# A change to a kernel

A Trainium2 kernel in Tile. Each change is traced through the code before it is run; then its result is given, and at the end why.

## The inputs

From the reference program:

~~~python
D_MODEL = 1024
BATCH = 1
SEQ = 256
DEPTH = 1
D_MIX = D_MODEL
HEAD_DIM = 64
NSA_HEADS = 8
NSA_KV_HEADS = 2
NSA_WIDTH = NSA_HEADS * HEAD_DIM
KV_W = NSA_KV_HEADS * HEAD_DIM
CONV_GROUPS = 8
CONV_WIDTH = D_MIX - NSA_WIDTH
CONV_K = 3
CMP_BLK = 32
CMP_STRIDE = 16
SEL_BLK = 64
SEL_TOPN = 8
WINDOW = 512
Q_BLK = 64
FORCE_SCORE = 1e4
REL_BUCKETS = 32
REL_MAX_DIST = 128
PEER_HEADS = 8
PEER_NKEYS = 128
PEER_EXPERTS = PEER_NKEYS * PEER_NKEYS
PEER_QDIM = 128
PEER_TOPK = 16
PEER_CHUNK = 128
EPS = 1e-6
IN_SIZES = (NSA_WIDTH, KV_W, KV_W, KV_W, KV_W, KV_W, KV_W, NSA_HEADS * 3,
            CONV_WIDTH, CONV_WIDTH, CONV_WIDTH)
IN_COLS = sum(IN_SIZES)
SPLIT_POINTS = tuple(int(v) for v in np.cumsum(IN_SIZES)[:-1])
ATT_HEADS = 8
ATT_HEAD_DIM = 128
ATT_WIDTH = ATT_HEADS * ATT_HEAD_DIM
MOBA_BLOCK = 256
MOBA_TOPK = 3
Q_CHUNK = 128
ROPE_THETA = 500000.0
ROPE_DIM = ATT_HEAD_DIM // 4
GDN_HEADS = 8
GDN_KDIM = 128
GDN_VDIM = 128
GDN_KWIDTH = GDN_HEADS * GDN_KDIM
def setup_inputs(seed=0):
    out = dict(first_inputs(seed))
    for name, value in second_inputs(seed + 1).items():
        if name != "x":
            out[name + "_2"] = value
    return out
def setup_inputs(seed=0):
    import zlib
    import numpy as np
    out = dict(_drawn_inputs(seed))
    spreads = {}
    factors = {'ln_ffn_g': 2.837, 'cmp_pe_k': 8.0, 'norm_attn_g': 3.153, 'norm_conv_g': 3.226}
    for name, (base, spread) in spreads.items():
        noise = np.random.default_rng([zlib.crc32(name.encode()), seed]).standard_normal(out[name].shape)
        drawn = base * np.exp(spread * noise) if base else spread * noise
        out[name] = __import__('jax').numpy.asarray(drawn.astype(out[name].dtype))
    for name, factor in factors.items():
        out[name] = (out[name] * factor).astype(out[name].dtype)
    return out
~~~

## The kernel

This version passes the check below. Parts that the changes do not touch are left out, as marked.

~~~python
import numpy as np
from contextlib import ExitStack
import concourse.bass as bass
import concourse.tile as tile
from concourse import mybir
from concourse._compat import with_exitstack
F32 = mybir.dt.float32
F32R = mybir.dt.float32r
F16 = mybir.dt.float16
I32 = mybir.dt.int32
U32 = mybir.dt.uint32
AF = mybir.ActivationFunctionType
ALU = mybir.AluOpType
AX = mybir.AxisListType
PSUM = bass.MemoryType.PSUM
# ... lines 16 to 19 left out
        self.eng, self.pool, self.order, self.n, self.tag = eng, pool, order, ahead, tag
# ... lines 21 to 36 left out
        self.eng = nc.vector
# ... lines 38 to 56 left out
class Robin:
    def __init__(self, width):
        self.active, self.queue, self.width = [], [], width
    def add(self, gen):
        self.queue.append(gen)
# ... lines 62 to 70 left out
    def drain(self):
        while self.step():
            pass
# ... lines 74 to 80 left out
def tile_block(ctx, tc, a, VEC, out):
    nc = tc.nc
    V, S, P, T = nc.vector, nc.scalar, nc.gpsimd, nc.tensor
    ctx.enter_context(tc.manual_schedule())
    const = ctx.enter_context(tc.tile_pool(reuse_waits="tile", name="const", bufs=1))
    raw = ctx.enter_context(tc.tile_pool(reuse_waits="tile", name="raw", bufs=4))
    spl = ctx.enter_context(tc.tile_pool(reuse_waits="tile", name="spl", bufs=3))
    act = ctx.enter_context(tc.tile_pool(reuse_waits="tile", name="act", bufs=1))
    mmp = ctx.enter_context(tc.tile_pool(reuse_waits="tile", name="mmp", bufs=2, space=PSUM))
    xT = act.tile([128, 8, 256], F32, name="xT")
    vec = const.tile([128, a["vec"].shape[1]], F32, name="vec")
    blobs = {"vec": vec}
    def vc(name, i=0, n=None):
        b, o, w = VEC[name]
        return blobs[b][:, o + i:o + i + (w - i if n is None else n)]
    cn = vc
    ones = const.tile([128, 128], F32, name="ones")
    epst = const.tile([128, 1], F32, name="epst")
    V.memset(ones, 1.0)
    V.memset(epst, EPS)
    hH = act.tile([128, 8, 256], F32R, name="hH")
    hL = act.tile([128, 8, 256], F32R, name="hL")
    modT = const.tile([128, 48], F32, name="modT")
    w1 = Loads(nc.sync, raw, [a["w1"][i] for i in range(a["w1"].shape[0])], 4, "raw")
    ws = Splits(nc, w1, spl, 2)
    ph1 = ExitStack()
    nsa = ph1.enter_context(tc.tile_pool(reuse_waits="tile", name="nsa", bufs=1))
    n2 = ph1.enter_context(tc.tile_pool(reuse_waits="tile", name="n2", bufs=2))
    mp = ExitStack()
    modp = mp.enter_context(tc.tile_pool(reuse_waits="tile", name="modp", bufs=1))
    modr = mp.enter_context(tc.tile_pool(reuse_waits="tile", name="modr", bufs=4))
# ... lines 112 to 121 left out
    def rstd_bc(parts, n, name, pool=n2):
        ps = mmp.tile([128, 256], F32, tag="mm", name="ss")
# ... lines 124 to 126 left out
        S.activation(r, ps, AF.Sqrt, bias=epst, scale=1.0 / n)
# ... lines 128 to 144 left out
    bias = nsa.tile([128, 8, 256], F32, name="bias")
# ... lines 146 to 155 left out
        V.tensor_scalar(t, src, scale, shift, op0=ALU.mult, op1=ALU.add)
# ... lines 157 to 163 left out
        for _ in range(min(n, len(pending))):
            mod_col(m2.next(), pending.pop(0))
            m2.fill()
    def unit_T():
        H, L = ws.next()
        ps = mmp.tile([128, 256], F32, tag="mm", name="pj")
        split3(nc, ps, [((H[:, 128 * k:128 * k + 128], L[:, 128 * k:128 * k + 128]), (hH[:, k], hL[:, k])) for k in range(8)])
        return ps
# ... lines 172 to 182 left out
    px = ph1.enter_context(tc.tile_pool(reuse_waits="tile", name="px", bufs=2, space=PSUM))
    def proj():
# ... lines 185 to 190 left out
        ps = [px.tile([128, 256], F32, tag=t, name="pv", bufs=1) for t in ("s1", "s0")]
        for u in range(2):
            H, L = ws.next()
            for tt in range(2):
                s = slice(128 * tt, 128 * tt + 128)
                for kk in range(4):
                    k = 4 * u + kk
                    cs = slice(256 * kk, 256 * kk + 256)
# ... lines 199 to 202 left out
        for tt in range(2):
# ... lines 204 to 206 left out
        for tt in range(2):
            pt = px.tile([128, 24], F32, tag="t", name="pg")
# ... lines 209 to 232 left out
    def compress():
        for i, (w2, pe) in enumerate((("wk2", "pek"), ("wv2", "pev"))):
            blk = n2.tile([128, 32, 15], F32, tag="blk", name="blk")
            src = kcT[:, i]
# ... lines 237 to 264 left out
    def cmp_attn():
        for tt in range(2):
# ... lines 267 to 274 left out
            for g in range(2):
                V.tensor_tensor(e[:, 4 * g:4 * g + 4], ps[g], vc("cbias", 128 * tt + 64 * g, 64).rearrange("p (h n) -> p h n", h=4), op=ALU.add)
            V.tensor_reduce(m, e, axis=AX.X, op=ALU.max)
            V.tensor_tensor(e, e, m.to_broadcast([128, 8, 16]), op=ALU.subtract)
            S.activation(e, e, AF.Exp)
            yield
            V.tensor_reduce(m, e, axis=AX.X, op=ALU.add)
            V.reciprocal(m, m)
            V.scalar_tensor_tensor(m, gN[:, tt].rearrange("p (h b) -> p h b", b=3)[:, :, 0:1], cn("rowm")[:, tt:tt + 1], m, ALU.mult, ALU.mult)
            V.tensor_tensor(e, e, m.to_broadcast([128, 8, 16]), op=ALU.mult)
            pt = px.tile([128, 128], F32, tag="t", name="ct")
            T.transpose(pt, e.rearrange("p h n -> p (h n)"), cn("ident"))
            yield
            S.copy(PcT[:, tt], pt)
    ops = {}
    def head(h):
# ... lines 291 to 295 left out
        T.matmul(s1, lhsT=qT[p0:p0 + 64, m, 128:256], rhs=ks, start=True, stop=True)
        T.matmul(s0, lhsT=qT[p0:p0 + 64, m, 0:128], rhs=ks.rearrange("p (b k) -> p b k", b=2)[:, :, 0:128], start=True, stop=True)
# ... lines 298 to 302 left out
        for b in range(2):
            V.tensor_tensor_reduce(e0[:, b], s0[:, 128 * b:128 * b + 128], bias[:, h, 128:256], 1.0, NEG, ALU.add, ALU.max, mx[:, b:b + 1])
            V.tensor_tensor_reduce(e1[:, b], s1[:, 256 * b:256 * b + 256], bias[:, h], 1.0, NEG, ALU.add, ALU.max, mx[:, 2 + b:3 + b])
        V.tensor_scalar(mx, mx, -1.0, None, op0=ALU.mult)
        yield
        for b in range(2):
            S.activation(e0[:, b], e0[:, b], AF.Exp, bias=mx[:, b:b + 1], accum_out=sm[:, b:b + 1])
            S.activation(e1[:, b], e1[:, b], AF.Exp, bias=mx[:, 2 + b:3 + b], accum_out=sm[:, 2 + b:3 + b])
        yield
        V.reciprocal(sm, sm)
# ... lines 313 to 319 left out
        for b in range(2):
            T.transpose(t0[:, b, 0:128], e0[:, b], cn("ident"))
            T.transpose(t0[:, b, 128:256], e1[:, b, 0:128], cn("ident"))
            T.transpose(t1[:, b], e1[:, b, 128:256], cn("ident"))
# ... lines 324 to 326 left out
        S.copy(p0t, t0)
# ... lines 328 to 333 left out
        for b in range(2):
            vs = lambda kt: vN[:, kt, 128 * b + 64 * g:128 * b + 64 * g + 64]
            last = (b == 1 and g == 1)
            T.matmul(o[p0:p0 + 64], lhsT=vs(0), rhs=p0t[:, b], start=False, stop=False, skip_group_check=True)
            T.matmul(o[p0:p0 + 64, 128:256], lhsT=vs(1), rhs=p1t[:, b], start=False, stop=last, skip_group_check=True)
        yield
        if g == 1:
            S.copy(oa[:, m], ops.pop(m))
# ... lines 342 to 360 left out
    rr.drain()
    V.tensor_tensor(modT[:, 16:48], modT[:, 16:48], vc("bmod", 16, 32), op=ALU.add)
    V.scalar_tensor_tensor(A2, modT[:, 32:40], 1.0, vc("lnffn"), ALU.add, ALU.mult)
    for half, src in ((1, oc), (0, oa)):
        sqm = n2.tile([128, 4, 256], F32, tag="sqm", name="sqm")
        S.activation(sqm, src, AF.Square)
        r = rstd_bc([sqm[:, k] for k in range(4)], 512, "rs")
        for k in range(4):
            t = n2.tile([128, 256], F32, tag="aff", name="aff")
            kk = 4 * half + k
            V.scalar_tensor_tensor(t, src[:, k], vc("nmix", kk, 1), r, ALU.mult, ALU.mult)
            S.copy(hH[:, kk], t)
            V.tensor_tensor(hL[:, kk], t, hH[:, kk].bitcast(F32), op=ALU.subtract)
    sq2 = nsa.tile([128, 8, 256], F32, tag="sq", name="sq2")
    for k in range(8):
        V.scalar_tensor_tensor(xT[:, k], unit_T(), modT[:, 16 + k:17 + k], xT[:, k], ALU.mult, ALU.add)
        S.activation(sq2[:, k], xT[:, k], AF.Square)
    rs2 = rstd_bc([sq2[:, k] for k in range(8)], 1024, "rs")
    for k in range(8):
        t = n2.tile([128, 256], F32, tag="aff", name="aff")
        t2 = n2.tile([128, 256], F32, tag="aff2", name="aff2")
        V.scalar_tensor_tensor(t, xT[:, k], A2[:, k:k + 1], rs2, ALU.mult, ALU.mult)
        V.tensor_scalar(t2, t, modT[:, 24 + k:25 + k], None, op0=ALU.add)
        S.copy(hH[:, k], t2)
        V.tensor_tensor(hL[:, k], t2, hH[:, k].bitcast(F32), op=ALU.subtract)
# ... lines 386 to 389 left out
    HALF = 64
# ... lines 391 to 393 left out
    NC = SEG[8] + 8
    pe_ = ExitStack()
    ou = ExitStack()
    pk_p = pe_.enter_context(tc.tile_pool(reuse_waits="tile", name="pk_p", bufs=1))
    actp = pe_.enter_context(tc.tile_pool(reuse_waits="tile", name="actp", bufs=NA + 2))
    wp = pe_.enter_context(tc.tile_pool(reuse_waits="tile", name="wp", bufs=2))
    gps = pe_.enter_context(tc.tile_pool(reuse_waits="tile", name="gps", bufs=2, space=PSUM))
    G = pk_p.tile([128, HALF, 256], F32, name="G")
# ... lines 402 to 404 left out
    V.tensor_copy(iota2, cn("iota").unsqueeze(2).to_broadcast([128, 128, 2]))
    ro = ExitStack()
    rp1 = ro.enter_context(tc.tile_pool(reuse_waits="tile", name="rp1", bufs=1))
    rp2 = ro.enter_context(tc.tile_pool(reuse_waits="tile", name="rp2", bufs=2))
    rps = ro.enter_context(tc.tile_pool(reuse_waits="tile", name="rps", bufs=1, space=PSUM))
    pk = [actp.tile([128, 2, 128], F32, tag="act", name="pk") for _ in range(4)]
    qp = [actp.tile([128, 256], F32, tag="act", name="qp") for _ in range(8)]
# ... lines 412 to 416 left out
    for half in range(2):
        j0 = half * HALF
        seq += [("u", j0 + j) for j in range(NA)]
        seq.append(("g", half))
        for j in range(HALF):
            seq.append(("v", j0 + j))
            if NA + j < HALF:
# ... lines 424 to 426 left out
    for h in range(8):
        S.copy(qp[h], unit_T())
    ul.fill()
    scs = {}
    def scores(tt):
        ts_ = slice(128 * tt, 128 * tt + 128)
# ... lines 433 to 439 left out
    def routing(tt):
        ts_ = slice(128 * tt, 128 * tt + 128)
# ... lines 442 to 460 left out
        cs = rp1.tile([128, 8, NC], F32, tag="cs", name="cs")
        ce = rp1.tile([128, 8, NC], F32, tag="ce", name="ce")
        for dst, src in ((cs, v16), (ce, xf)):
            for i in range(8):
                n = NA_SEG[i]
                V.tensor_tensor(dst[:, :, SEG[i]:SEG[i] + n], src[:, :, 1, 0:n], src[:, :, 0, i:i + 1].to_broadcast([128, 8, n]), op=ALU.add)
            V.tensor_tensor(dst[:, :, SEG[8]:NC], src[:, :, 0, 8:16], src[:, :, 1, 0:1].to_broadcast([128, 8, 8]), op=ALU.add)
# ... lines 468 to 471 left out
        for h in range(8):
            wk = rp2.tile([128, NC], F32, tag="wk", name="wk")
            a8, b8 = tv[:, h, 0:8], tv[:, h, 8:16]
            V.max(a8, cs[:, h])
            V.max_index(tx[:, h, 0:8], a8, cs[:, h])
            V.match_replace(wk, a8, cs[:, h], NEG)
# ... lines 478 to 483 left out
        V.tensor_tensor(gt, tv, tv[:, :, 0:1].to_broadcast([128, 8, 16]), op=ALU.subtract)
        S.activation(gt, gt, AF.Exp)
        yield 0.8
        ev = rp1.tile([128, 8, 16], F32, tag="ev", name="ev")
        for h in range(8):
            eq = rp2.tile([128, 16, NC], F32, tag="eq", name="eq")
            V.tensor_tensor(eq, cn("iota")[:, 0:NC].unsqueeze(1).to_broadcast([128, 16, NC]),
                            txf[:, h].unsqueeze(2).to_broadcast([128, 16, NC]), op=ALU.is_equal)
            P.tensor_tensor(eq, eq, ce[:, h].unsqueeze(1).to_broadcast([128, 16, NC]), op=ALU.mult)
# ... lines 493 to 496 left out
        V.tensor_reduce(sm, gt, axis=AX.X, op=ALU.add)
        V.reciprocal(sm, sm)
        V.tensor_tensor(gt, gt, sm.to_broadcast([128, 8, 16]), op=ALU.mult)
# ... lines 500 to 503 left out
        T.transpose(pe, ev.rearrange("p h k -> p (h k)"), cn("ident"))
        T.transpose(pg, gt.rearrange("p h k -> p (h k)"), cn("ident"))
# ... lines 506 to 512 left out
        r1 = rp1.tile([128, 128], F32, tag="r1", name="r1")
        V.tensor_scalar(r1, pg, GS, None, op0=ALU.mult)
        V.tensor_copy(gB[:, 0, ts_], r1)
        V.tensor_tensor(gB[:, 1, ts_], r1, gB[:, 0, ts_], op=ALU.subtract)
        yield 1.8
    def gates(half, tt):
        prev = None
        for b in range(16):
            t0 = 128 * tt + 8 * b
            A8 = wp.tile([128, 4, 128, 2], F16, tag="A8", name="A8")
            B8 = wp.tile([128, 4, HALF, 2], F16, tag="B8", name="B8")
            Bk = wp.tile([128, 2, 4, HALF, 2], F16, tag="Bk", name="Bk")
# ... lines 525 to 527 left out
            V.tensor_tensor(B8, iota2[:, HALF * half:HALF * half + HALF].unsqueeze(1).to_broadcast([128, 4, HALF, 2]), bc(iT[:, 1], HALF), op=ALU.is_equal)
            for k in range(2):
                V.tensor_tensor(Bk[:, k], B8, bc(gB[:, k], HALF), op=ALU.mult)
            ps = gps.tile([128, 8, HALF], F32, tag="g", name="gp")
# ... lines 532 to 534 left out
            if prev is not None:
                S.activation(G[:, :, prev[1]:prev[1] + 8], prev[0].rearrange("p t j -> p j t"), AF.Copy, scale=1.0 / GS)
            prev = (ps, t0)
            yield 1.9
        S.activation(G[:, :, prev[1]:prev[1] + 8], prev[0].rearrange("p t j -> p j t"), AF.Copy, scale=1.0 / GS)
    def aux0():
        scores(0)
        yield 0.5
        for tt in range(2):
            yield from routing(tt)
            yield from gates(0, tt)
    def aux1():
        for tt in range(2):
            yield from gates(1, tt)
    acts, wts = {}, {}
    def gated(j):
        w = wp2.tile([128, 256], F32, tag="w", name="w")
        V.tensor_tensor(w, acts.pop(j), G[:, j % HALF], op=ALU.mult)
        return w
    def parts(j, w):
        wh = wp2.tile([128, 256], F32R, tag="whh", name="whh")
        wl = wp2.tile([128, 256], F32R, tag="wll", name="wll")
        S.copy(wh, w)
        V.tensor_tensor(wl, w, wh.bitcast(F32), op=ALU.subtract)
        wts[j] = (wh, wl)
    aux = aux0()
    credit = 0.0
    for kind, j in seq:
        if kind == "u":
            us.eng = P if aux is not None else V
            H, L = us.next()
            ps = mmp.tile([128, 256], F32, tag="mm", name="au")
            split3(nc, ps, [((H[:, 128 * k:128 * k + 128], L[:, 128 * k:128 * k + 128]), (hH[:, k], hL[:, k])) for k in range(8)])
# ... lines 568 to 570 left out
            if aux is not None:
                credit += 2.75
                while credit > 0:
                    cost = next(aux, None)
                    if cost is None:
                        break
                    credit -= cost
        elif kind == "g":
            for _ in aux:
                pass
            if j == 0:
                ro.close()
                wp2 = pe_.enter_context(tc.tile_pool(reuse_waits="tile", name="wp2", bufs=2))
                outp = ou.enter_context(tc.tile_pool(reuse_waits="tile", name="outp", bufs=1, space=PSUM, side="right"))
                po = [outp.tile([128, 2, 256], F32, name=f"po{i}") for i in range(4)]
            aux = None
        else:
# ... lines 588 to 597 stand in the diff
                ks = slice(128 * k, 128 * k + 128)
                T.matmul(o, lhsT=H[:, ks], rhs=wh, start=(first and k % 2 == 0), stop=False, skip_group_check=True)
                T.matmul(o, lhsT=H[:, ks], rhs=wl, start=False, stop=False, skip_group_check=True)
                T.matmul(o, lhsT=L[:, ks], rhs=wh, start=False, stop=last, skip_group_check=True)
            if j == HALF - 1:
                aux = aux1()
# ... lines 604 to 612 stand in the diff
    blk2 = b2.tile([128, a["blk2"].shape[1]], F32, name="blk2")
    blobs["blk2"] = blk2
    nc.gpsimd.dma_start(blk2, a["blk2"])
    w2l = Loads(nc.sync, raw, [a["w2"][i] for i in range(a["w2"].shape[0])], 4, "raw")
    ws = Splits(nc, w2l, spl, 2)
# ... lines 618 to 626 stand in the diff
        V.scalar_tensor_tensor(xT[:, k], po[k // 2][:, k % 2], modT[:, 40 + k:41 + k], xT[:, k], ALU.mult, ALU.add)
        q1 = nmp.tile([128, 256], F32, tag="q1", name="q1")
        q2 = nmp.tile([128, 256], F32, tag="q2", name="q2")
        S.activation(q2, xT[:, k], AF.Square, scale=vc("lnfin", k, 1))
        S.activation(q1, xT[:, k], AF.Square)
        T.matmul(sB, lhsT=ones, rhs=q2, start=(k == 0), stop=(k == 7))
        T.matmul(sA, lhsT=ones, rhs=q1, start=(k == 0), stop=(k == 7))
    ou.close()
    qs = ctx.enter_context(tc.tile_pool(reuse_waits="tile", name="qs", bufs=2, space=PSUM))
    r1 = b2.tile([128, 256], F32, name="r1")
    r12 = nmp.tile([128, 256], F32, tag="r12", name="r12", bufs=1)
    V.tensor_scalar(r12, sA, EPS, 1024.0 * EPS * EPS, op0=ALU.mult, op1=ALU.add)
# ... lines 639 to 644 stand in the diff
        V.scalar_tensor_tensor(t, xT[:, k], wpre[:, k:k + 1], r12, ALU.mult, ALU.mult)
# ... lines 646 to 658 stand in the diff
    MA = b2.tile([128, 8, 2, 384], F32, name="MA")
    se = ExitStack()
    sep = se.enter_context(tc.tile_pool(reuse_waits="tile", name="sep", bufs=1))
    sel = sep.tile([128, 24, 128], F32R, name="sel")
    RH = sep.tile([128, 256], F32R, name="RH")
    RL = sep.tile([128, 256], F32R, name="RL")
    V.memset(R, 0.0)
    for i, r0 in enumerate((0, 32, 64)):
        P.tensor_copy(sel[:, 8 * i:8 * i + 8], cn("ident")[:, r0:r0 + 8].unsqueeze(2).to_broadcast([128, 8, 128]))
    dsc = ctx.enter_context(tc.tile_pool(name="dsc", bufs=1, space=bass.MemoryType.DRAM))
    dM = dsc.tile([128, 256], F32, name="dM")
    dU = dsc.tile([128, 256], F32, name="dU")
    dT = dsc.tile([128, 256], F32, name="dT")
# ... lines 672 to 687 stand in the diff
        V.reciprocal(z_, z_)
        yield
        V.tensor_tensor(z_, z_, u_, op=ALU.mult)
        V.tensor_tensor(z2, z_, z_, op=ALU.mult)
        yield
        V.tensor_scalar(p_, z2, 1.0 / 19.0, None, op0=ALU.mult)
        for d in (17.0, 15.0, 13.0, 11.0, 9.0, 7.0, 5.0, 3.0):
# ... lines 695 to 698 left out
        V.tensor_scalar(x_, x_, 0.0, None, op0=ALU.max)
        yield
        V.scalar_tensor_tensor(p_, p_, 2.0, x_, ALU.mult, ALU.add)
        V.tensor_scalar(p_, p_, ea, -1.0, op0=ALU.mult, op1=ALU.mult)
        yield
        for tt in range(2):
            s = slice(128 * tt, 128 * tt + 128)
            V.tensor_tensor_scan(R[0:8, s], ones[0:8], p_[:, s], 0.0, ALU.mult, ALU.add)
    ssq = qs.tile([128, 256], F32, tag="a", name="ssq")
    def conv_unit(ch):
        ps = unit_T()
        w = lambda j: vc("convw2", 4 * ch + j, 1)
        y = w3.tile([128, 256], F32, tag="y", name="y", bufs=3)
        S.activation(y, ps, AF.Copy, scale=w(3))
        for j in (2, 1, 0):
            d = 3 - j
# ... lines 715 to 723 stand in the diff
    def key_rows():
        S.activation(rr_, ssq, AF.Sqrt, bias=epst)
        V.reciprocal(rr_, rr_)
        V.tensor_copy(R[96:104], rr_[96:104])
        V.tensor_scalar(R[64:72], rr_[64:72], float(128 ** -0.5), None, op0=ALU.mult)
# ... lines 729 to 734 stand in the diff
            pt = qs.tile([128, 192], F32, tag="c", name="pt2")
            T.transpose(pt[:, 0:128], R[:, s], cn("ident"))
            T.transpose(pt[:, 128:160], bT[32:64, s], cn("ident")[32:64, 32:64])
            V.tensor_copy(RC[:, tt], pt[:, 0:128])
            V.tensor_copy(bC[:, tt], pt[:, 128:160])
        yield
    def gdn_head(h):
        gb = qs.tile([128, 256], F32, tag="a", name="gb")
        rb = qs.tile([128, 2, 256], F32, tag="b", name="rb")
        s1 = qs.tile([128, 2, 128], F32, tag="a", name="gs1")
        s0 = qs.tile([128, 2, 256], F32, tag="b", name="gs0")
# ... lines 746 to 748 left out
        T.matmul(s1, lhsT=kq[h][:, 0, 128:256], rhs=kq[h][:, :, 128:256], start=True, stop=True)
        T.matmul(s0, lhsT=kq[h][:, 0, 0:128], rhs=kq[h], start=True, stop=True)
        yield
        e = sep.tile([128, 3, 128], F32, tag="e", name="e", bufs=2)
        dc = w3.tile([128, 1], F32, tag="dc", name="dc")
        V.scalar_tensor_tensor(e[:, 0], gb[:, 0:128], RC[:, 0, h:h + 1], cn("mk"), ALU.subtract, ALU.add)
        V.scalar_tensor_tensor(e[:, 1], gb[:, 128:256], RC[:, 1, h:h + 1], cn("mk"), ALU.subtract, ALU.add)
        V.tensor_tensor(dc, gb[:, 127:128], RC[:, 0, h:h + 1], op=ALU.subtract)
        S.activation(e[:, 2], gb[:, 128:256], AF.Exp, bias=dc)
        S.activation(e[:, 0:2], e[:, 0:2], AF.Exp)
# ... lines 759 to 763 left out
        for c, src, tt in ((0, s0[:, :, 0:128], 0), (1, s1, 1), (2, s0[:, :, 128:256], 0)):
            cs = slice(128 * c, 128 * c + 128)
            V.scalar_tensor_tensor(MA[:, h, :, cs], src, RC[:, tt, 96 + h:97 + h], e2[:, :, cs], ALU.mult, ALU.mult)
        yield
    def v_head(h, vt):
        for tt in range(2):
            pt = qs.tile([128, 128], F32, tag="a", name="vt")
            T.transpose(pt, vt[:, 128 * tt:128 * tt + 128], cn("ident"))
            S.activation(bv[:, h, tt], pt, AF.Copy, scale=bC[:, tt, h:h + 1])
    inv = ExitStack()
    iv = {}
    def open_inv():
        small.close()
        se.close()
        iv["p"] = inv.enter_context(tc.tile_pool(reuse_waits="tile", name="ivp", bufs=1))
        iv["w"] = inv.enter_context(tc.tile_pool(reuse_waits="tile", name="ivw", bufs=2))
    def invert():
        for b in range(8):
            for tt in range(2):
                dst = bass.AP(tensor=dM.tensor, offset=dM.offset + 4096 * b + 256 * tt, ap=[[16, 16], [512, 8], [1, 16]])
                nc.sync.dma_start(dst, MA[16 * b:16 * b + 16, :, 0, 128 * tt + 16 * b:128 * tt + 16 * b + 16])
# ... lines 785 to 789 left out
        V.memset(Tt, 0.0)
        V.memset(Tt.rearrange("p a b -> p (a b)")[:, 0:256:17], 1.0)
        nc.sync.dma_start(D_.rearrange("p a b -> p (a b)"), dM)
        yield
        yield
        yield
        for i in range(1, 16):
# ... lines 797 to 803 stand in the diff
        nc.sync.dma_start(dT, Tn.rearrange("p a b -> p (a b)"))
        yield
        for d, m in ((dU, Um), (dT, Tm)):
            for b in range(8):
# ... lines 808 to 815 stand in the diff
                cl = iv["w"].tile([128, 2, 2, 128], F32, tag="cl", name="cl")
                for i in range(2):
                    P.tensor_tensor(cl[:, i], MA[:, 2 * q + i, 0, 0:256].rearrange("p (t d) -> p t d", t=2),
                                    vc("lv", 128 * l, 128).unsqueeze(1).to_broadcast([128, 2, 128]), op=ALU.mult)
                px_ = qs.tile([128, 2, 2, 128], F32, tag="a", name="lx")
                for i in range(4):
                    h, tt = 2 * q + i // 2, i % 2
                    T.matmul(px_[:, i // 2, tt], lhsT=cl[:, i // 2, tt], rhs=Tm[:, h, tt], start=True, stop=True)
                xs = iv["w"].tile([128, 2, 2, 128], F32, tag="xs", name="xs")
                S.copy(xs, px_)
                yield
                pu_ = qs.tile([128, 2, 2, 128], F32, tag="b", name="lu")
                for i in range(4):
                    h, tt = 2 * q + i // 2, i % 2
                    T.matmul(pu_[:, i // 2, tt], lhsT=xs[:, i // 2, tt], rhs=Um[:, h, tt], start=True, stop=True)
                if l < 2:
                    pt_ = qs.tile([128, 2, 2, 128], F32, tag="b", name="lt")
                    for i in range(4):
                        h, tt = 2 * q + i // 2, i % 2
                        T.matmul(pt_[:, i // 2, tt], lhsT=Um[:, h, tt], rhs=xs[:, i // 2, tt], start=True, stop=True)
# ... lines 836 to 842 stand in the diff
        T.matmul(p1, lhsT=Um[:, h, 0], rhs=bv[:, h, 0], start=True, stop=True)
        yield
        S.copy(uu[:, 0], p1)
        p2 = qs.tile([128, 128], F32, tag="b", name="p2")
        T.matmul(p2, lhsT=MA[:, h, 0, 256:384], rhs=uu[:, 0], start=True, stop=True)
        yield
        V.tensor_tensor(bv[:, h, 1], bv[:, h, 1], p2, op=ALU.subtract)
        p3 = qs.tile([128, 128], F32, tag="a", name="p3")
        T.matmul(p3, lhsT=Um[:, h, 1], rhs=bv[:, h, 1], start=True, stop=True)
        yield
        S.copy(uu[:, 1], p3)
        po_ = qs.tile([128, 256], F32, tag="b", name="po_")
# ... lines 855 to 858 left out
        q1 = w3.tile([128, 256], F32, tag="q1", name="q1", bufs=3)
        S.activation(q1, po_, AF.Square)
        V.scalar_tensor_tensor(zb[:, h], po_, vc("gnw"), zb[:, h], ALU.mult, ALU.mult)
        if h % 2 == 0:
            gss[h // 2] = qs.tile([128, 2, 256], F32, tag="c", name="gss")
        yield
        T.matmul(gss[h // 2][:, h % 2], lhsT=ones, rhs=q1, start=True, stop=True)
        if h % 4 == 3:
            yield
            for i in (h // 2 - 1, h // 2):
                r = iv["w"].tile([128, 2, 256], F32, tag="gr", name="gr")
# ... lines 870 to 875 stand in the diff
            sw = iv["w"].tile([32, 2, 256], F32, tag="sw", name="sw")
            V.stream_shuffle(sw, xs_[0:32], list(range(16, 32)) + list(range(16)))
            V.tensor_tensor(xs_[0:32], xs_[0:32], vc("rope", 0, 256)[0:32].unsqueeze(1).to_broadcast([32, 2, 256]), op=ALU.mult)
            yield
            P.tensor_tensor(sw, sw, vc("rope", 256, 256)[0:32].unsqueeze(1).to_broadcast([32, 2, 256]), op=ALU.mult)
            yield
            V.tensor_tensor(xs_[0:32], xs_[0:32], sw, op=ALU.add)
    sc2 = float(128 ** -0.5)
    def att_head(h):
        s = qs.tile([128, 384], F32, tag="c", name="as")
        T.matmul(s[:, 128:384], lhsT=qa[:, h, 128:256], rhs=ka[:, h], start=True, stop=True)
        T.matmul(s[:, 0:128], lhsT=qa[:, h, 0:128], rhs=ka[:, h, 0:128], start=True, stop=True)
        yield
        e = iv["w"].tile([128, 384], F32, tag="ae", name="ae", bufs=3)
        mx = w3.tile([128, 4], F32, tag="amx", name="amx", bufs=3)
        V.tensor_tensor_reduce(e[:, 0:128], s[:, 0:128], cn("mq"), 1.0, NEG, ALU.add, ALU.max, mx[:, 0:1])
        V.tensor_tensor(e[:, 256:384], s[:, 256:384], cn("mq"), op=ALU.add)
        V.tensor_copy(e[:, 128:256], s[:, 128:256])
        V.tensor_reduce(mx[:, 1:2], e[:, 128:384], axis=AX.X, op=ALU.max)
        V.tensor_scalar(mx[:, 0:2], mx[:, 0:2], -sc2, None, op0=ALU.mult)
        yield
        S.activation(e[:, 0:128], e[:, 0:128], AF.Exp, bias=mx[:, 0:1], scale=sc2, accum_out=mx[:, 2:3])
        S.activation(e[:, 128:384], e[:, 128:384], AF.Exp, bias=mx[:, 1:2], scale=sc2, accum_out=mx[:, 3:4])
        yield
        V.reciprocal(mx[:, 2:4], mx[:, 2:4])
        V.tensor_scalar(e[:, 0:128], e[:, 0:128], mx[:, 2:3], None, op0=ALU.mult)
        V.tensor_scalar(e[:, 128:384], e[:, 128:384], mx[:, 3:4], None, op0=ALU.mult)
        yield
        pt = qs.tile([128, 384], F32, tag="c", name="ap")
        for i in range(3):
            T.transpose(pt[:, 128 * i:128 * i + 128], e[:, 128 * i:128 * i + 128], cn("ident"))
        yield
        pT = iv["w"].tile([128, 384], F32, tag="apT", name="apT")
        S.copy(pT, pt)
        yield
        o = qs.tile([128, 256], F32, tag="c", name="ao")
        T.matmul(o, lhsT=va[:, 0, 128 * h:128 * h + 128], rhs=pT[:, 0:256], start=True, stop=False)
# ... lines 913 to 920 stand in the diff
    def silu_gate(z):
        ps = unit_T()
        t = w3.tile([128, 256], F32, tag="th", name="th")
        S.activation(t, ps, AF.Tanh, scale=0.5)
        V.scalar_tensor_tensor(z, t, 1.0, ps, ALU.add, ALU.mult)
    gd, at, misc = Robin(1), Robin(1), Robin(1)
    def slot(ng=1, na=1, nm=1):
        for r, n in ((gd, ng), (at, na), (misc, nm)):
# ... lines 929 to 958 stand in the diff
    gd.drain()
    open_inv()
    ws.eng = V
    gd.add(invert())
    at.add(rope(qa))
    at.add(rope(ka))
    for n in range(2):
        ps = [mmp.tile([128, 512], F32, tag="mm", name="pva") for _ in range(2)]
        for u in range(4):
            H, L = ws.next()
            for tt in range(2):
                s = slice(128 * tt, 128 * tt + 128)
                for kk in range(2):
                    k = 2 * u + kk
                    cs = slice(512 * kk, 512 * kk + 512)
                    T.matmul(ps[tt], lhsT=hH[:, k, s], rhs=H[:, cs], start=(k == 0), stop=False)
                    T.matmul(ps[tt], lhsT=hH[:, k, s], rhs=L[:, cs], start=False, stop=False)
                    T.matmul(ps[tt], lhsT=hL[:, k, s], rhs=H[:, cs], start=False, stop=(k == 7))
            slot(1, 2)
        for tt in range(2):
# ... lines 979 to 1058 stand in the diff
                s = slice(128 * tt, 128 * tt + 128)
# ... lines 1060 to 1082 stand in the diff
    u = w[:, cols].reshape(k, 128, n).transpose(1, 0, 2)
    if n < 128:
        u = np.concatenate([u, np.zeros((128, k, 128 - n), w.dtype)], axis=2)
    return u.reshape(128, k * 128)
def _n_units(w, c0, n):
    k = w.shape[0] // 128
    per = 1024 // n
# ... lines 1090 to 1099 left out
def _vec(blob, parts):
    off = 0
    for name, a in parts:
        VEC[name] = (blob, off, a.shape[1])
        off += a.shape[1]
    return np.concatenate([a.astype(np.float32, copy=False) for _, a in parts], axis=1)
def layout(inp):
    g = {k: np.asarray(v) for k, v in inp.items()}
    f32 = np.float32
    L = {}
    x = g["x"][0]
    L["xT"] = x.T.reshape(8, 128, 256).transpose(1, 0, 2).reshape(128, 2048)
    L["c"] = g["c"]
    L["wmod"] = g["w_mod"][0].T.reshape(48, 128, 1024)
    w = g["w_in"][0]
    r = np.arange
    o = dict(q=0, kc=512, vc=640, ks=768, vs=896, kw=1024, vw=1152, gt=1280, cb=1304, cc=1816, ch=2328)
    units = [_t_unit(w, r(o[n], o[n] + 128)) for n in ("kc", "vc", "ks", "kw")]
# ... lines 1118 to 1122 left out
    for i in range(4):
        for n in ("cc", "ch", "cb"):
# ... lines 1125 to 1132 left out
    L["w1"] = np.stack(units)
    u = g["peer_u"][0].reshape(128, 128, 8, 128)
    L["pu"] = u.transpose(1, 3, 2, 0).reshape(128, 128, 1024)
    L["pv"] = g["peer_v"][0].reshape(128, 128, 1024).transpose(1, 0, 2)
# ... lines 1137 to 1153 left out
    L["w2"] = np.stack(units)
    L["postw"] = g["post_norm_w_2"]
    pk = g["peer_keys"][0]
    L["pk"] = pk.transpose(1, 3, 0, 2).reshape(128, 1024)
# ... lines 1158 to 1160 left out
    L["cw1"] = np.stack([cw1(g["cmp_wk1"][0]), cw1(g["cmp_wv1"][0])])
# ... lines 1162 to 1171 left out
    L["rbias"] = rb.reshape(128, 2048)
# ... lines 1173 to 1179 left out
    parts = [
        ("bmod", _col(g["b_mod"][0])), ("lnmix", _col(g["ln_mix_g"][0])), ("lnffn", _col(g["ln_ffn_g"][0])),
        ("nmix", _col(pg)), ("convw", g["conv_w"][0][:, 0].reshape(3, 4, 128).transpose(2, 1, 0).reshape(128, 12)),
        ("lnfin", _col(g["ln_final_g"])), ("pre2", _col(g["pre_norm_w_2"][0])),
        ("gnw", _col(g["gdn_norm_w_2"][0])),
        ("convw2", g["conv_w_2"][0].reshape(4, 24, 128).transpose(2, 1, 0).reshape(128, 96)),
# ... lines 1186 to 1194 left out
    parts.append(("adt", al))
    con = [("ident", np.eye(128, dtype=f32)), ("iota", np.broadcast_to(np.arange(128, dtype=f32), (128, 128)))]
# ... lines 1197 to 1200 left out
    for mm in range(4):
        for gg in range(2):
            hm[:, mm, gg] = (hn // 16 == mm + 4 * gg)[:, None]
    rowm = (t >= 31).astype(f32).reshape(2, 128).T
    parts2 += [("rep", rep), ("hm", hm.reshape(128, 512)), ("rowm", rowm)]
    L["vec"] = _vec("vec", parts + con)
    L["nsav"] = _vec("nsav", parts2)
# ... lines 1208 to 1210 left out
    zk = np.zeros((128, 136), f32)
    zk[:, 40] = 1
    zk[:, 104] = 1
    zq = np.zeros((128, 136), f32)
    zq[:, 72] = 1
# ... lines 1216 to 1223 left out
    L["blk2"] = _vec("blk2", [("mk", mk), ("mq", mq), ("zk", zk), ("zq", zq), ("lv", np.concatenate(lv, axis=1)), ("rope", rope)])
    return {k: np.ascontiguousarray(v) for k, v in L.items()}
def kernel(**inputs):
    import concourse.bacc as _bacc
    from concourse.bass_utils import run_bass_kernel_spmd as _run
# ... lines 1229 to 1236 left out
~~~

## The check

Each version is built for the chip and then run in the instruction-level simulator with its race detector on. The run must end, and the outputs must be finite and agree with the reference within bounds. A version can fail by a data race, a semaphore race, a deadlock, NaN or inf, wrong values, a read of memory that it has not written, or a refusal by the build. The simulator fills memory that was never written with NaN and refuses most reads of bytes that still belong to an earlier tile. Tile gives a tile its slot at its first write; tiles of one tag take their slots in the order in which the code first writes them, while other ready work may be reordered; a deadlock over slots is found when the kernel is built. The race detector takes semaphore waits and drains, with what follows from them, as order. Queue order serves between TensorE's matmuls and transposes, except in the row-tile case below; on another engine it does not order a compute instruction's write after an earlier compute instruction's read, whatever the distance. It also counts as data races, when nothing orders them, two engines on one PSUM bank and 32-partition quadrant, reads included; two matmuls from different row tiles of one tiling mode into one bank and quadrant; and two Pool instructions in which different Q7 cores both read or both write the same 16 partitions, the cores being counted from each operand's start partition. A wait on an engine's compute instruction covers its earlier compute instructions. Most reads of SBUF or PSUM bytes last written under another tensor's name are refused, padding included.

## Change 1, to the kernel above

~~~diff
--- before.py
+++ after.py
@@ -588,10 +588,9 @@
             if j % HALF == 0:
                 parts(j, gated(j))
             wh, wl = wts.pop(j)
-            w = gated(j + 1) if (j + 1) % HALF else None
+            if (j + 1) % HALF:
+                parts(j + 1, gated(j + 1))
             H, L = us.next()
-            if w is not None:
-                parts(j + 1, w)
             first, last = j == 0, j == NK - 1
             for k in range(8):
                 o = po[k // 2][:, k % 2]
@@ -604,9 +603,9 @@
                 credit = 0.0
     pe_.close()
     b2 = ctx.enter_context(tc.tile_pool(reuse_waits="tile", name="b2", bufs=1))
-    ring = ctx.enter_context(tc.tile_pool(reuse_waits="tile", name="ring", bufs=8))
-    def big(name, dt=F32):
-        return ring.tile([128, 2048], dt, tag="big", name=name)
+    ring = ctx.enter_context(tc.tile_pool(reuse_waits="tile", name="ring", bufs=1))
+    def big(name, i, dt=F32):
+        return ring.tile([128, 2048], dt, tag=f"big{i}", name=name)
     def heads(t):
         return t.rearrange("p (h t) -> p h t", h=8)
     w3 = ctx.enter_context(tc.tile_pool(reuse_waits="tile", name="w3", bufs=2))
@@ -618,9 +617,11 @@
     ws.fill()
     wpre = b2.tile([128, 8], F32, name="wpre")
     V.tensor_tensor(wpre, vc("lnfin"), vc("pre2"), op=ALU.mult)
-    V.tensor_scalar(vc("convw2", 64, 32), vc("convw2", 64, 32), 0.5, None, op0=ALU.mult)
+    V.tensor_scalar(vc("convw2"), vc("convw2"), 0.5, None, op0=ALU.mult)
     nm = ExitStack()
     nmp = nm.enter_context(tc.tile_pool(reuse_waits="tile", name="nmp", bufs=3))
+    dum = b2.tile([128, 1], F32, name="dum")
+    S.activation(dum, epst, AF.Sqrt)
     sA = mmp.tile([128, 256], F32, tag="mm", name="sA")
     sB = mmp.tile([128, 256], F32, tag="mm", name="sB")
     for k in range(8):
@@ -639,6 +640,7 @@
     V.tensor_tensor(r12, r12, sB, op=ALU.add)
     S.activation(r12, r12, AF.Sqrt, scale=1.0 / 1024)
     S.activation(r1, sA, AF.Sqrt, bias=epst, scale=1.0 / 1024)
+    S.activation(dum, epst, AF.Tanh)
     V.reciprocal(r12, r12)
     for k in range(8):
         t = nmp.tile([128, 256], F32, tag="aff", name="aff")
@@ -646,13 +648,13 @@
         S.copy(hH[:, k], t)
         (P if k % 3 == 2 else V).tensor_tensor(hL[:, k], t, hH[:, k].bitcast(F32), op=ALU.subtract)
     nm.close()
-    kqr = [big("kqa").rearrange("p (h x t) -> p h x t", h=4, x=2), big("kqb").rearrange("p (h x t) -> p h x t", h=4, x=2)]
+    kqr = [big("kqa", 0).rearrange("p (h x t) -> p h x t", h=4, x=2), big("kqb", 1).rearrange("p (h x t) -> p h x t", h=4, x=2)]
     kq = [kqr[h // 4][:, h % 4] for h in range(8)]
-    qa, ka = heads(big("qa")), heads(big("ka"))
-    va = big("va").rearrange("p (t d) -> p t d", t=2)
-    Tm = big("Tm").rearrange("p (h t d) -> p h t d", h=8, t=2)
-    bv = big("bv").rearrange("p (h t d) -> p h t d", h=8, t=2)
-    Um = big("Um").rearrange("p (h t d) -> p h t d", h=8, t=2)
+    qa, ka = heads(big("qa", 2)), heads(big("ka", 3))
+    va = big("va", 4).rearrange("p (t d) -> p t d", t=2)
+    Tm = big("Tm", 5).rearrange("p (h t d) -> p h t d", h=8, t=2)
+    bv = big("bv", 6).rearrange("p (h t d) -> p h t d", h=8, t=2)
+    Um = big("Um", 7).rearrange("p (h t d) -> p h t d", h=8, t=2)
     R = b2.tile([128, 256], F32, name="R")
     RC = b2.tile([128, 2, 128], F32, name="RC")
     bC = b2.tile([128, 2, 32], F32, name="bC")
@@ -672,16 +674,18 @@
     small = ExitStack()
     sp = small.enter_context(tc.tile_pool(reuse_waits="tile", name="sp", bufs=1))
     rows = lambda nm: sp.tile([8, 256], F32, name=nm)
-    ps = unit_T()
     x_, u_, z_, z2, p_ = [rows(n) for n in ("x_", "u_", "z_", "z2", "p_")]
     bT = sp.tile([64, 256], F32, name="bT")
     ea = sp.tile([8, 1], F32, name="ea")
-    S.activation(bT[32:64], ps[32:64], AF.Tanh, scale=0.5)
-    S.activation(x_, ps[0:8], AF.Identity, bias=vc("adt", 1, 1)[0:8])
-    S.activation(u_, x_, AF.Abs)
-    S.activation(u_, u_, AF.Exp, scale=-1.0)
-    S.activation(ea, vc("adt", 0, 1)[0:8], AF.Exp)
+    V.tensor_copy(bT, unit_T()[0:64])
     def decay():
+        S.activation(x_, bT[0:8], AF.Identity, bias=vc("adt", 1, 1)[0:8])
+        S.activation(u_, x_, AF.Abs)
+        S.activation(u_, u_, AF.Exp, scale=-1.0)
+        yield
+        S.activation(bT[32:64], bT[32:64], AF.Tanh, scale=0.5)
+        S.activation(ea, vc("adt", 0, 1)[0:8], AF.Exp)
+        yield
         V.tensor_scalar(bT[32:64], bT[32:64], 0.5, 0.5, op0=ALU.mult, op1=ALU.add)
         V.tensor_scalar(z_, u_, 2.0, None, op0=ALU.add)
         yield
@@ -715,9 +719,12 @@
             V.scalar_tensor_tensor(y[:, d:256], ps[:, 0:256 - d], w(j), y[:, d:256], ALU.mult, ALU.add)
         return y
     late = []
-    def sum_sq(h, i, z, y):
+    def silu(dst, y):
+        th = w3.tile([128, 256], F32, tag="th", name="th")
+        S.activation(th, y, AF.Tanh)
+        V.scalar_tensor_tensor(dst, th, 1.0, y, ALU.add, ALU.mult)
+    def sum_sq(h, i, z):
         q1 = w3.tile([128, 256], F32, tag="q1", name="q1", bufs=3)
-        S.activation(kq[h][:, i], y, AF.Silu)
         S.activation(q1, kq[h][:, i], AF.Square)
         late.append(lambda: T.matmul(ssq, lhsT=vc(z, 8 - h, 128), rhs=q1, start=(h == 0 and i == 0), stop=(h == 7 and i == 1)))
     rr_ = sp.tile([128, 256], F32, name="rr_")
@@ -729,6 +736,7 @@
         V.tensor_tensor(R[32:40], rr_[32:40], bT[32:40], op=ALU.mult)
         S.copy(RH, R)
         V.tensor_tensor(RL, R, RH.bitcast(F32), op=ALU.subtract)
+        yield
         yield
         for tt in range(2):
             s = slice(128 * tt, 128 * tt + 128)
@@ -797,7 +805,7 @@
             pv_ = pr_[:, 0:i * i].rearrange("p (c j) -> p c j", c=i)
             V.tensor_tensor(pv_, Tt[:, 0:i, 0:i], D_[:, 0:i, i].unsqueeze(1).to_broadcast([128, i, i]), op=ALU.mult)
             V.tensor_reduce(Tt[:, 0:i, i], pv_, axis=AX.X, op=ALU.add, negate=True)
-            if i in (6, 10, 13):
+            if i in (7, 11):
                 yield
         V.tensor_copy(Tn, Tt.rearrange("p c j -> p j c"))
         nc.sync.dma_start(dU, Tt.rearrange("p a b -> p (a b)"))
@@ -808,8 +816,8 @@
                 dst = m.rearrange("p h t d -> p (h t) d")[16 * b:16 * b + 16, :, 16 * b:16 * b + 16]
                 src = bass.AP(tensor=d.tensor, offset=d.offset + 4096 * b, ap=[[16, 16], [256, 16], [1, 16]])
                 nc.sync.dma_start(dst, src)
-        yield
-        yield
+        for _ in range(4):
+            yield
         for l in range(3):
             for q in range(4):
                 hs = slice(2 * q, 2 * q + 2)
@@ -836,7 +844,7 @@
                     V.tensor_tensor(Tm[:, hs], Tm[:, hs], pt_, op=ALU.subtract)
                 V.tensor_tensor(Um[:, hs], Um[:, hs], pu_, op=ALU.subtract)
                 yield
-    gss = {}
+    gss, normed = {}, []
     def gdn_out(h):
         uu = iv["w"].tile([128, 2, 128], F32, tag="uu", name="uu", bufs=3)
         p1 = qs.tile([128, 128], F32, tag="a", name="p1")
@@ -870,6 +878,7 @@
                 S.activation(r, gss[i], AF.Sqrt, bias=epst, scale=1.0 / 128)
                 V.reciprocal(r, r)
                 V.tensor_tensor(zb[:, 2 * i:2 * i + 2], zb[:, 2 * i:2 * i + 2], r, op=ALU.mult)
+            normed.extend(range(h - 3, h + 1))
     def rope(x):
         for g in range(4):
             xs_ = x[:, 2 * g:2 * g + 2]
@@ -913,8 +922,8 @@
         T.matmul(o[:, 128:256], lhsT=va[:, 1, 128 * h:128 * h + 128], rhs=pT[:, 256:384], start=False, stop=True)
         yield
         V.tensor_tensor(za[:, h], za[:, h], o, op=ALU.mult)
-    def two_part(dst, src):
-        for h in range(8):
+    def two_part(dst, src, hs):
+        for h in hs:
             S.activation(dst[0][:, h], src[:, h], AF.Copy, scale=0.5)
             V.scalar_tensor_tensor(dst[1][:, h], src[:, h], 0.5, dst[0][:, h].bitcast(F32), ALU.mult, ALU.subtract)
             yield
@@ -929,30 +938,37 @@
             for _ in range(n):
                 r.step()
     misc.add(decay())
-    prev = None
-    for h in range(8):
-        for i, (ch, z) in enumerate(((8 + h, "zk"), (h, "zq"))):
-            ws.eng = V if (2 * h + i) % 3 == 2 else P
-            y = conv_unit(ch)
-            if late:
-                late.pop(0)()
-            if prev is not None:
-                sum_sq(*prev)
-            prev = (h, i, z, y)
-            slot()
+    prev = last = None
+    for n in range(18):
+        if n < 16:
+            h, i = n // 2, n % 2
+            ws.eng = V if n % 3 == 2 else P
+            y = conv_unit(8 * (1 - i) + h)
+        else:
+            S.copy(qa[:, n - 16], unit_T())
+        if late:
+            late.pop(0)()
+        if last is not None:
+            sum_sq(*last)
+        last = None
+        if prev is not None:
+            h_, i_, y_ = prev
+            silu(kq[h_][:, i_], y_)
+            last = (h_, i_, ("zk", "zq")[i_])
+        prev = (h, i, y) if n < 16 else None
+        slot()
     misc.drain()
-    sum_sq(*prev)
-    for h in range(8):
+    P.memset(Tm, 0.0)
+    P.memset(Um, 0.0)
+    for h in range(2, 8):
         S.copy(qa[:, h], unit_T())
-        if h == 0:
-            P.memset(Tm, 0.0)
-            P.memset(Um, 0.0)
+        if h == 2:
             for f in late:
                 f()
             gd.add(key_rows())
             for hh in range(8):
                 gd.add(gdn_head(hh))
-        slot(2)
+        slot(1 if h < 4 else 2)
     for h in range(8):
         S.copy(ka[:, h], unit_T())
         slot(2)
@@ -979,80 +995,91 @@
             S.copy(va[:, tt, 512 * n:512 * n + 512], ps[tt])
     at.drain()
     at.width = 3
+    za, zb = heads(big("za", 0)), heads(big("zb", 1))
+    for h in range(8):
+        at.add(att_head(h))
     prev = last = None
     for h in range(9):
         y = conv_unit(16 + h) if h < 8 else None
         if prev is not None:
-            th = w3.tile([128, 256], F32, tag="th", name="th")
             vt = w3.tile([128, 256], F32, tag="vt", name="vt")
-            S.activation(th, prev, AF.Tanh)
-            V.scalar_tensor_tensor(vt, th, 1.0, prev, ALU.add, ALU.mult)
+            silu(vt, prev)
             if last is not None:
                 v_head(h - 2, last)
             last = vt
         prev = y
         if h < 8:
-            slot(1, 0)
+            slot()
     v_head(7, last)
-    za, zb = heads(big("za")), heads(big("zb"))
     for h in range(8):
         silu_gate(za[:, h])
-        at.add(att_head(h))
-        slot()
+        slot(2)
     for h in range(8):
         silu_gate(zb[:, h])
-        slot()
-    ga_, gb_ = heads(big("ga_")), heads(big("gb_"))
-    for h in range(8):
-        S.activation(ga_[:, h], unit_T(), AF.Tanh, scale=0.5)
-        slot()
+        slot(2)
     at.drain()
     gd.drain()
-    aH, aL = heads(big("aH", F32R)), heads(big("aL", F32R))
+    ga_, gb_ = heads(big("ga_", 2)), heads(big("gb_", 3))
+    aH, aL = heads(big("aH", 4, F32R)), heads(big("aL", 5, F32R))
     at.width = 1
-    at.add(two_part((aH, aL), za))
+    at.add(two_part((aH, aL), za, range(8)))
     gd.width = 3
     for h in range(8):
         gd.add(gdn_out(h))
-    for h in range(8):
-        S.activation(gb_[:, h], unit_T(), AF.Tanh, scale=0.5)
-        slot()
+    for g in (ga_, gb_):
+        for h in range(8):
+            S.activation(g[:, h], unit_T(), AF.Tanh, scale=0.5)
+            slot()
     at.drain()
     def branch(xh, xl):
         H, L = ws.next()
         ps = mmp.tile([128, 256], F32, tag="mm", name="br")
         split3(nc, ps, [((H[:, 128 * k:128 * k + 128], L[:, 128 * k:128 * k + 128]), (xh[:, k], xl[:, k])) for k in range(8)])
         return ps
+    V.reciprocal(r1, r1)
+    x3n = big("x3n", 0).rearrange("p (t d) -> p t d", t=2)
+    def transposed():
+        for k in range(8):
+            x3 = w3.tile([128, 256], F32, tag="vt", name="x3")
+            V.scalar_tensor_tensor(x3, xT[:, k], vc("lnfin", k, 1), r1, ALU.mult, ALU.mult)
+            yield
+            for tt in range(2):
+                pt = mmp.tile([128, 128], F32, tag="mm", name="xt")
+                T.transpose(pt, x3[:, 128 * tt:128 * tt + 128], cn("ident"))
+                S.copy(x3n[:, tt, 128 * k:128 * k + 128], pt)
+            yield
+    def split_b():
+        for h in range(8):
+            while h not in normed:
+                yield
+            yield from two_part((hH, hL), zb, [h])
+    at.add(transposed())
+    misc.add(split_b())
     for k in range(8):
         V.scalar_tensor_tensor(ga_[:, k], ga_[:, k], 1.0, branch(aH, aL), ALU.add, ALU.mult)
-        slot(2)
+        slot(2, 2, 2)
     gd.drain()
-    bH, bL = heads(big("bH", F32R)), heads(big("bL", F32R))
-    for _ in two_part((bH, bL), zb):
-        pass
+    misc.drain()
+    gd.drain()
+    at.drain()
+    mH, mL = heads(big("mH", 6, F32R)), heads(big("mL", 7, F32R))
     inv.close()
     fin = ctx.enter_context(tc.tile_pool(reuse_waits="tile", name="fin", bufs=2))
     postw = fin.tile([128, 1024], F32, name="postw", bufs=1)
     nc.gpsimd.dma_start(postw, bass.AP(tensor=a["postw"].tensor, offset=a["postw"].offset, ap=[[0, 128], [1, 1024]]))
-    V.reciprocal(r1, r1)
-    x3n = big("x3n").rearrange("p (t d) -> p t d", t=2)
     for k in range(8):
         t = w3.tile([128, 256], F32, tag="y", name="ob", bufs=3)
-        V.scalar_tensor_tensor(t, gb_[:, k], 1.0, branch(bH, bL), ALU.add, ALU.mult)
+        V.scalar_tensor_tensor(t, gb_[:, k], 1.0, branch(hH, hL), ALU.add, ALU.mult)
         V.tensor_tensor(t, t, ga_[:, k], op=ALU.add)
-        S.activation(hH[:, k], t, AF.Copy, scale=0.5)
-        V.scalar_tensor_tensor(hL[:, k], t, 0.5, hH[:, k].bitcast(F32), ALU.mult, ALU.subtract)
-        x3 = w3.tile([128, 256], F32, tag="q1", name="x3", bufs=3)
-        V.scalar_tensor_tensor(x3, xT[:, k], vc("lnfin", k, 1), r1, ALU.mult, ALU.mult)
-        pt = qs.tile([128, 2, 128], F32, tag="c", name="xt")
-        for tt in range(2):
-            T.transpose(pt[:, tt], x3[:, 128 * tt:128 * tt + 128], cn("ident"))
-        S.copy(x3n[:, :, 128 * k:128 * k + 128], pt)
-    pf = {}
+        S.activation(mH[:, k], t, AF.Copy, scale=0.5)
+        V.scalar_tensor_tensor(mL[:, k], t, 0.5, mH[:, k].bitcast(F32), ALU.mult, ALU.subtract)
     st = fin.tile([128, 2, 2], F32, name="st")
+    rf = fin.tile([128, 2], F32, name="rf")
+    pw = {}
+    S.activation(dum, epst, AF.Sqrt)
     for n in range(2):
-        for tt in range(2):
-            pf[tt, n] = qs.tile([128, 512], F32, tag="ab"[n], name="pf")
+        pf = [qs.tile([128, 512], F32, tag="ab"[n], name="pf") for _ in range(2)]
+        ns = slice(512 * n, 512 * n + 512)
         for u in range(4):
             H, L = ws.next()
             for tt in range(2):
@@ -1060,23 +1087,23 @@
                 for kk in range(2):
                     k = 2 * u + kk
                     cs = slice(512 * kk, 512 * kk + 512)
-                    T.matmul(pf[tt, n], lhsT=hH[:, k, s], rhs=H[:, cs], start=(k == 0), stop=False)
-                    T.matmul(pf[tt, n], lhsT=hH[:, k, s], rhs=L[:, cs], start=False, stop=False)
-                    T.matmul(pf[tt, n], lhsT=hL[:, k, s], rhs=H[:, cs], start=False, stop=(k == 7))
+                    T.matmul(pf[tt], lhsT=mH[:, k, s], rhs=H[:, cs], start=(k == 0), stop=False)
+                    T.matmul(pf[tt], lhsT=mH[:, k, s], rhs=L[:, cs], start=False, stop=False)
+                    T.matmul(pf[tt], lhsT=mL[:, k, s], rhs=H[:, cs], start=False, stop=(k == 7))
         for tt in range(2):
             jk = fin.tile([128, 512], F32, tag="jk", name="jk")
-            S.activation(jk, pf[tt, n], AF.Square, accum_out=st[:, tt, n:n + 1])
-    rf = fin.tile([128, 2, 1], F32, name="rf")
-    V.tensor_tensor(rf, st[:, :, 0:1], st[:, :, 1:2], op=ALU.add)
-    S.activation(rf, rf, AF.Sqrt, bias=epst, scale=1.0 / 1024)
-    V.reciprocal(rf, rf)
+            S.activation(jk, pf[tt], AF.Square, accum_out=st[:, tt, n:n + 1])
+            pw[tt, n] = fin.tile([128, 512], F32, tag=f"pw{tt}{n}", name="pw", bufs=1)
+            V.tensor_tensor(pw[tt, n], pf[tt], postw[:, ns], op=ALU.mult)
     for tt in range(2):
+        r = rf[:, tt:tt + 1]
+        V.tensor_tensor(r, st[:, tt, 0:1], st[:, tt, 1:2], op=ALU.add)
+        S.activation(r, r, AF.Sqrt, bias=epst, scale=1.0 / 1024)
+        V.reciprocal(r, r)
         for n in range(2):
-            fo = fin.tile([128, 512], F32, tag="fo", name="fo")
-            s = slice(512 * n, 512 * n + 512)
-            V.scalar_tensor_tensor(fo, pf[tt, n], rf[:, tt], postw[:, s], ALU.mult, ALU.mult)
-            V.tensor_tensor(fo, fo, x3n[:, tt, s], op=ALU.add)
-            nc.sync.dma_start(out[128 * tt:128 * tt + 128, s], fo)
+            ns = slice(512 * n, 512 * n + 512)
+            V.scalar_tensor_tensor(pw[tt, n], pw[tt, n], r, x3n[:, tt, ns], ALU.mult, ALU.add)
+            nc.sync.dma_start(out[128 * tt:128 * tt + 128, ns], pw[tt, n])
 def _t_unit(w, cols):
     k = w.shape[0] // 128
     n = len(cols)
~~~

### Trace

1. Hunks in order.
 - Expert loop: `parts(j + 1, ...)` moves ahead of `us.next()`; tags "whh", "wll", "w" in `wp2`.
 - Ring: one tag with 8 slots becomes tags big0 to big7 with one slot each.
 - `convw2`: all 96 columns are halved, not only columns 64 to 95. `dum` and dummy Sqrt/Tanh activations are new.
 - `decay`: `bT` is copied from PSUM first, and the activations become generator steps.
 - `silu`: tanh form replaces AF.Silu. `key_rows` and `invert` get different yields.
 - `normed` list and `two_part(..., hs)` are new.
 - Conv loop: 18 trips, a three-stage pipeline, the first two `qa` heads inside it.
 - v loop: `za`, `zb` named and all `att_head` generators queued before it; `slot()` replaces `slot(1, 0)`.
 - Tail: `ga_`/`gb_`, `transposed`, `split_b`, `mH`/`mL`, `pw`.

2. Expert loop. At j=0, parts(0) then parts(1) fill both "whh" slots. At j=1, parts(2) takes slot 0, whose readers are the j=0 matmuls, issued before. At j=63 no next part is made, and j=64 starts again with parts(64). Two live pairs fit two slots.

3. Silu arithmetic. With halved weights y is half the conv output c. `(tanh(y) + 1) * y` is c/2·(1+tanh(c/2)), which equals silu(c). Channels 0 to 15 now go through this and 16 to 23 did before. `vc("convw2")` spans all 24·4 columns. Values hold.

4. `decay`. `V.tensor_copy(bT, unit_T()[0:64])` writes 64 partitions before `x_` reads rows 0:8 and Tanh rows 32:64. `misc.drain()` precedes `key_rows`, so rows 32:40 and the decay scan exist when read.

5. Conv loop. n=0 makes y; n=1 gives silu(0); n=2 gives sum_sq(0), appended to `late`; n=3 pops it. n=17 gives sum_sq of n=15, and the final `late` entry is emitted at h=2, before `key_rows`. The start and stop matmuls keep their places. Weight order is unchanged: 16 convs, `qa` 0 and 1, then `qa` 2 to 7.

6. Ring reuse. `za`/`zb` take the slots of `kqa`/`kqb`, last read by `gdn_head`, before the `gd.drain()` ahead of `open_inv`. `ga_`, `gb_`, `aH`, `aL` take qa, ka, va, Tm after both drains. `x3n` takes za after `at.drain()`; `mH`, `mL` take bv and Um after `gd.drain()`. All earlier readers are emitted before.

7. The queued attention heads. The last act of each is `V.tensor_tensor(za[:, h], za[:, h], o, op=ALU.mult)`. The only other writer of `za[:, h]` is `silu_gate(za[:, h])`. Previously `at.add(att_head(h))` came after that gate, so order held at any rate. Now all are added first, so it rests on counting steps.
 Yields in `att_head`: after scores, after the max scaling, after the exps, after the normalisation, after the transposes, after the `pT` copy, after `o`. Seven yields, so the eighth `next` reads `za`.
 The v loop calls `slot()` for h=0 to 7, which is `at.step()` eight times, all before `silu_gate(za[:, 0])`. Can head 0 take eight advances in eight calls?

8. `Robin.step` is left out (lines 62 to 70), so its pace must be inferred from printed uses. If one call advances every active generator, head 0 makes its eighth advance at call 8. If one call advances a single generator in rotation over width 3, head 0 has about three to four by then and would end after call 16, when every `za` head is written.
 The passing code bears on this. Old attention had 24 calls in the za, zb and ga_ loops, for 64 advances; with three advanced per call, 64 fits about 24 calls. Old `gdn_out` likewise had 8 + 16 = 24 calls at width 3. New `split_b` waits on `normed`, which is useful during the branch loop only if head 3 finishes well before its end. All fit a call that advances every active generator.

9. A second suspicion: three heads' scores in tag "c" with two slots. If three became active at once, s of head 2 would wait on head 0's V reads, while V's queue would first hold the next conv, which needs TensorE stuck behind s. Does activation happen all at once? Old `gdn_out` was also queued eight at once at width 3, with p1 in tag "a" of two slots, and the next gb_ activation on ScalarE ahead of `S.copy(uu[:, 0], p1)`. That would have locked the same way, yet it passed. So generators appear to enter one per call, and this suspicion closes on that inference. Staggered, head 0 still starts at call 1 if entry precedes advancing.

10. Following it under that pace: v loop h=0, scores; h=1, maxima; h=2, exps; h=3, normalise; h=4, transposes; h=5, copy; h=6, `o`; h=7, `za[:, 0]` is read. No instruction has written `za`; big0 still holds `kqa`'s bytes. The read is of bytes that this tile never had. Head 1 would likewise reach its product at call 9, where only `za[:, 0]` has been gated. If entry followed advancing, head 0 would land at call 9, just after its gate, and heads 1 and 2 just after theirs; that variant would survive.

11. Remaining places. `transposed` puts `pt` in `mmp` tag "mm" beside `br`; each is read at once by S.copy or V, so two slots rotate. `split_b` writes `hH` after the last `unit_T`, and the branch uses aH/aL. `misc.drain()` follows `gd.drain()`, so `normed` is full. In the tail, `pf` uses two slots per tag, `pw` has its own tags, and `rf` slices are [128, 1]. `dum` is written by ScalarE only and not read. The Trainium skill's ScalarE page makes the added Sqrt/Tanh matter only for table loads.

12. Weighing. Everything but the attention queue closes. There the order of gate and product is no longer fixed by the code but by eight calls against eight advances, and the inferred pace puts the read one call too early. The forecast is a read of `za` before it is written. The doubt is the unseen `step`.

Verdict before the run: it reads memory that it has not written, or goes out of bounds (chance of passing: 40 in 100).

### Result

The version read memory that it had not written, or went out of bounds.

~~~text
RuntimeError: Attempt to read data for sbuf tensor za_15142 (id: 2149) accessed memory that's potentially conflicting with
  - kqa_13371 (line 608, id: 1919)
~~~

## Trying a fix

Step 10 found it: `za_15142` (id 2149) is read by `att_head`'s product while big0 still holds `kqa_13371` (line 608, id 1919). A repair must make either order of gate and product correct; delaying slots would rest on the unseen `Robin.step`.

~~~diff
--- before.py
+++ after.py
@@ -891,4 +891,5 @@
             V.tensor_tensor(xs_[0:32], xs_[0:32], sw, op=ALU.add)
     sc2 = float(128 ** -0.5)
+    begun = set()
     def att_head(h):
         s = qs.tile([128, 384], F32, tag="c", name="as")
@@ -922,5 +923,9 @@
         T.matmul(o[:, 128:256], lhsT=va[:, 1, 128 * h:128 * h + 128], rhs=pT[:, 256:384], start=False, stop=True)
         yield
-        V.tensor_tensor(za[:, h], za[:, h], o, op=ALU.mult)
+        if h in begun:
+            V.tensor_tensor(za[:, h], za[:, h], o, op=ALU.mult)
+        else:
+            V.tensor_copy(za[:, h], o)
+            begun.add(h)
     def two_part(dst, src, hs):
         for h in hs:
@@ -928,9 +933,13 @@
             V.scalar_tensor_tensor(dst[1][:, h], src[:, h], 0.5, dst[0][:, h].bitcast(F32), ALU.mult, ALU.subtract)
             yield
-    def silu_gate(z):
+    def silu_gate(z, filled=False):
         ps = unit_T()
         t = w3.tile([128, 256], F32, tag="th", name="th")
         S.activation(t, ps, AF.Tanh, scale=0.5)
-        V.scalar_tensor_tensor(z, t, 1.0, ps, ALU.add, ALU.mult)
+        if filled:
+            V.scalar_tensor_tensor(t, t, 1.0, ps, ALU.add, ALU.mult)
+            V.tensor_tensor(z, z, t, op=ALU.mult)
+        else:
+            V.scalar_tensor_tensor(z, t, 1.0, ps, ALU.add, ALU.mult)
     gd, at, misc = Robin(1), Robin(1), Robin(1)
     def slot(ng=1, na=1, nm=1):
@@ -1013,5 +1022,6 @@
     v_head(7, last)
     for h in range(8):
-        silu_gate(za[:, h])
+        silu_gate(za[:, h], h in begun)
+        begun.add(h)
         slot(2)
     for h in range(8):
~~~

Whichever of gate and product comes first writes `za[:, h]`, and the second multiplies, so no unwritten head is read at any pace. The values are the same products. No tile or slot is added, `o` still leaves PSUM at the same place, and `t` is updated in place. The main risk is a second fault in the reworked tail or the ring's reuse, which the early stop may have hidden. Chance of passing: 83 in 100.

The patched version passed the check.

The run bears the cause out: with no head read before its first write, the refusal is gone. That `za[:, h]` is correct with gate and product in either order follows from the code; which orders the run took depends on the left-out `Robin.step`. That a repair must make either order correct was too strong: queuing each `att_head(h)` after its gate, as before the change, would also remove the fault, but would give up the overlap with the v loop. The patched version was not run on a chip. It cures the fault and adds no ordering: `begun` is settled while the code is traced, and the second writer multiplies. The overlap of attention with the v loop stays. The price is one more VectorE instruction for each head whose product comes first. `zb` needs no such mend: its gates precede `gdn_out`.

## Why change 1 failed

The deciding rule is the check's: most reads of SBUF or PSUM bytes last written under another tensor's name are refused, and the product's read of `za[:, h]` is such a read. Before the change, `at.add(att_head(h))` stood after `silu_gate(za[:, h])`, so the gate came first whatever pace the left-out `Robin.step` sets. A chip would be harmed too, by the code (not run): the product uses stale bytes, then `silu_gate` overwrites it and the attention of each head whose product came first is lost. The message names no head.

The trace in hindsight. The forecast was right, and step 10 decided it. Steps 8 to 10 rested on the left-out `Robin.step`; its pace was inferred from 64 advances over 24 older calls and from `gdn_out` at width 3. The failure speaks against entry after advancing at one head per call, left open in step 10, which would have put head 0 at call 9, after its gate. The patched version works at either pace, so its pass settles nothing more about `step`.

To carry over. When generators are queued before the code that writes a tile they read, count each one's yields against the advances that the step calls before that write give it, for the first generator and the later ones, unless the code is right in either order.
